# A change to a kernel

A Trainium2 kernel in Tile for eight cores. Each change is traced through the code before it is run; then its result is given, and at the end why.

## The inputs

From the reference program:

~~~python
D_MODEL = 2048
BATCH = 1
SEQ = 256
DEPTH = 1
N_META = 16
CHUNK = 64
MIX_WIDTH = D_MODEL
GLA_WIDTH = MIX_WIDTH // 2
POOL_WIDTH = MIX_WIDTH - GLA_WIDTH
GLA_HEADS = 4
GLA_DV = GLA_WIDTH // GLA_HEADS
GLA_DK = GLA_DV // 2
GLA_KW = GLA_HEADS * GLA_DK
GATE_RANK = 16
GATE_TAU = 16.0
POOL_WINDOWS = (2, 4, 8, 16)
POOL_GROUPS = len(POOL_WINDOWS)
POOL_GC = POOL_WIDTH // POOL_GROUPS
D_FF = 4 * D_MODEL
EPS = 1e-6
SPLIT_POINTS = (
    GLA_KW,
    2 * GLA_KW,
    2 * GLA_KW + GLA_WIDTH,
    2 * GLA_KW + 2 * GLA_WIDTH,
    2 * GLA_KW + 2 * GLA_WIDTH + GATE_RANK,
)
D_IN = 2 * GLA_KW + 2 * GLA_WIDTH + GATE_RANK + POOL_WIDTH
kernel_name = "hybrid_gla_multiscale_pool_meta"
_drawn_inputs = setup_float32
def setup_float32(seed: int = 0) -> dict:
    key = jax.random.key(0)
    ks = jax.random.split(key, 16)
    f32 = jnp.float32
    nrm = lambda k, shape, s: jax.random.normal(k, shape, f32) * s
    return {
        "x": nrm(ks[0], (BATCH, SEQ, D_MODEL), 1.0),
        "meta_tokens": nrm(ks[1], (N_META, D_MODEL), 1.0),
        "norm1_w": 1.0 + nrm(ks[2], (DEPTH, D_MODEL), 0.02),
        "w_in": nrm(ks[3], (DEPTH, D_MODEL, D_IN), D_MODEL ** -0.5),
        "gate_w2": nrm(ks[4], (DEPTH, GATE_RANK, GLA_KW), GATE_RANK ** -0.5),
        "gate_b": nrm(ks[5], (DEPTH, GLA_KW), 0.1),
        "gla_norm_w": 1.0 + nrm(ks[6], (DEPTH, GLA_DV), 0.02),
        "pool_w": nrm(ks[7], (DEPTH, POOL_GROUPS, POOL_GC, POOL_GC), POOL_GC ** -0.5),
        "pool_scale": 1.0 + nrm(ks[8], (DEPTH, POOL_WIDTH), 0.1),
        "w_out": nrm(ks[9], (DEPTH, MIX_WIDTH, D_MODEL), MIX_WIDTH ** -0.5),
        "norm2_w": 1.0 + nrm(ks[10], (DEPTH, D_MODEL), 0.02),
        "mlp_w1": nrm(ks[11], (DEPTH, D_MODEL, D_FF), D_MODEL ** -0.5),
        "mlp_w2": nrm(ks[12], (DEPTH, D_FF, D_MODEL), D_FF ** -0.5),
        "final_norm_w": 1.0 + nrm(ks[13], (D_MODEL,), 0.02),
    }
def setup_float32(seed=0):
    import zlib
    import numpy as np
    out = dict(_drawn_inputs(seed))
    spreads = {}
    factors = {'norm1_w': 3.012,
     'gate_b': 3.486,
     'gla_norm_w': 20.308,
     'norm2_w': 10.806,
     'final_norm_w': 21.343,
     'pool_scale': 3.202}
    for name, (base, spread) in spreads.items():
        noise = np.random.default_rng([zlib.crc32(name.encode()), seed]).standard_normal(out[name].shape)
        drawn = base * np.exp(spread * noise) if base else spread * noise
        out[name] = __import__('jax').numpy.asarray(drawn.astype(out[name].dtype))
    for name, factor in factors.items():
        out[name] = (out[name] * factor).astype(out[name].dtype)
    return out
def setup_inputs():
    return {k: jnp.asarray(v).astype(jnp.bfloat16) for k, v in setup_float32(0).items()}
~~~

## The kernel

This version passes the check below.

~~~python
import math
import ml_dtypes
import numpy as np
from concourse import mybir, bass
F32 = mybir.dt.float32
BF = mybir.dt.bfloat16
I32 = mybir.dt.int32
ALU = mybir.AluOpType
ACTF = mybir.ActivationFunctionType
AX = mybir.AxisListType
GROUPS = [list(range(8))]
EPS = 1e-6
D = 2048
KT = 16
def input_shard_spec():
    ax = ("core_a", "core_b", "hbm")
    head = ("core_a", "core_b")
    return {
        "gate_w2": (None, None, head),
        "gate_b": (None, head),
        "gla_norm_w": (None, "hbm"),
        "pool_w": (None, head, "hbm", None),
        "pool_scale": (None, head),
        "w_out": (None, None, ax),
        "norm2_w": (None, ax),
        "mlp_w1": (None, None, ax),
        "mlp_w2": (None, ax, None),
        "final_norm_w": (ax,),
    }
def _tables():
    per = np.zeros((8, 128, 258), np.float32)
    per16 = np.zeros((8, 16, 128), np.float32)
    for pid in range(8):
        w = (2, 4, 8, 16)[pid // 2]
        cur = np.zeros((128, 128), np.float32)
        prev = np.zeros((128, 128), np.float32)
        for t in range(128):
            for u in range(t - w + 1, t + 1):
                if u >= 0:
                    cur[u, t] += 1.0 / w
                else:
                    prev[128 + u, t] += 1.0 / w
            cur[t, t] -= 1.0
        per[pid, :, 0:128] = cur
        per[pid, :, 128:256] = prev
        per[pid, :, 256 + pid // 4] = 1.0
        per16[pid] = prev[112:128]
    return per.astype(ml_dtypes.bfloat16), per16.astype(ml_dtypes.bfloat16)
def kernel(tc, ins, outs):
    nc = tc.nc
    x, meta, w_in = ins["x"], ins["meta_tokens"], ins["w_in"]
    out = outs[0]
    per_np, per16_np = _tables()
    p_tab = nc.inline_tensor(per_np, name="core_table")
    p16_tab = nc.inline_tensor(per16_np, name="meta_table")
    from contextlib import ExitStack
    with ExitStack() as es:
        W = es.enter_context(tc.sbuf_pool(name="w", bufs=1))
        psT = es.enter_context(tc.psum_pool(name="psT", bufs=4))
        psA = es.enter_context(tc.psum_pool(name="psA", bufs=4))
        def sb(shape, dt, name, tag=None):
            return W.tile(shape, dt, name=name, tag=tag or name)
        def ptf(shape, name):
            return psT.tile(shape, F32, name=name, tag="T")
        def pt(shape, dt, name):
            return psT.tile(shape, dt, name=name, tag="T")
        def pa(shape, name):
            return psA.tile(shape, F32, name=name, tag="A")
        PIECES = [[(0, 64), (64, 64), (128, 64), (192, 64)], [(0, 64), (64, 64), (128, 64), (192, 32), (224, 32)]]
        C0 = 192
        NR = [144, 128]
        COL = [0, 144]
        KORD = [4, 5, 6, 7, 8, 9, 10, 11, 0, 1, 2, 3, 12, 13, 14, 15]
        poolG = [[sb([128, 8, 128], BF, f"poolG{b}_{h}") for h in range(2)] for b in range(2)]
        glaG = [sb([128, 8, 130], BF, f"glaG{b}") for b in range(2)]
        hG = [[sb([128, 8, 128 + 2 * h], BF, f"hG{b}_{h}") for h in range(2)] for b in range(2)]
        rG = [[sb([128, 8, n], BF, f"rG{b}_{j}") for j, (_, n) in enumerate(PIECES[b])] for b in range(2)]
        fG = [[sb([128, 8, C0], BF, f"fGa{b}"), sb([128, 8, 260 - C0], BF, f"fGb{b}")] for b in range(2)]
        pP = [sb([128, 16, NR[b]], BF, f"pP{b}") for b in range(2)]
        rA = [sb([128, 8, NR[b]], BF, f"rA{b}") for b in range(2)]
        rB = [sb([128, 8, NR[b]], BF, f"rB{b}") for b in range(2)]
        wgs = sb([128, 32], BF, "wgs")
        wgG = sb([128, 8, 32], BF, "wgG")
        wg = wgG[:].rearrange("p r (j c) -> p (r j) c", j=2)
        shared = [t[:] for t in [wgG] + rA + rB + poolG[0] + poolG[1] + glaG + hG[0] + hG[1] + rG[0] + rG[1] + fG[0] + fG[1]]
        cc = es.enter_context(tc.collective(replica_groups=GROUPS, shared_outs=shared, sems=28))
        es.enter_context(tc.manual_schedule())
        sems = list(cc.sems)
        def gather(dst, src):
            s = sems.pop()
            inc = cc.remote_dma_broadcast_einops(dst[:].bitcast(I32), src[:].bitcast(I32), remote_sem=s, repeat="R p f -> S p R f")
            cc.wait_inc(s, inc, acquire=[dst[:]])
        def a2a(dst, src):
            s = sems.pop()
            inc = cc.remote_dma_broadcast_einops(dst[:], src, remote_sem=s, rearrange="R p S c -> S p R c")
            cc.wait_inc(s, inc, acquire=[dst[:]])
        AHEAD = 4
        stream = []
        todo = []
        def after(d, inst, why):
            tc.add_manual_dep(d.ins, inst.ins.name, mybir.DependencyInfo(mybir.DependencyClass.Sync, mybir.DependencyReason.DATA), reason=why)
        def feed(upto, held_by=None):
            while len(stream) < upto and todo:
                out_, in_ = todo.pop(0)
                d = nc.sync.dma_start(out=out_, in_=in_)
                if held_by is not None:
                    after(d, held_by, "exchange first")
                    held_by = None
                if len(stream) >= AHEAD:
                    after(d, stream[-AHEAD], "pace")
                stream.append(d)
        xb = [sb([128, D], BF, f"x{b}") for b in range(2)]
        xm8 = sb([128, 256], BF, "xm8")
        n1r = sb([16, 128], BF, "n1r")
        win = sb([128, KT, 512], BF, "win")
        gw2 = sb([16, 128], BF, "gw2")
        gbr = sb([1, 128], BF, "gbr")
        vecs = sb([5, 128], BF, "vecs")
        ptab = sb([128, 258], BF, "ptab")
        tprev16 = sb([16, 128], BF, "ptab16")
        pw = sb([128, 256], BF, "pw")
        wv = w_in[0].rearrange("(k p) c -> p k c", p=128)
        for hf in range(2):
            nc.scalar.dma_start(out=xb[0][:, hf * 1024:hf * 1024 + 1024], in_=x[0, 0:128, hf * 1024:hf * 1024 + 1024])
        nc.scalar.dma_start(out=xm8[:], in_=meta[:, :].rearrange("r (c f) -> (r c) f", f=256))
        nc.sync.dma_start(out=n1r[:], in_=ins["norm1_w"][0, :].rearrange("(k p) -> k p", p=128))
        nc.scalar.preload_act_table_set("natural_log_exp_and_others")
        pid = nc.sync.partition_id()
        col = pid * 512 + (pid + 2) // 8 * 16
        def load_win(k0, k1):
            return nc.sync.dma_start(out=win[:, k0:k1, :], in_=wv[:, k0:k1, bass.ds(col, 512)])
        nc.sync.dma_start(out=wgs[:].rearrange("p (j c) -> p j c", j=2), in_=wv[:, bass.ds(pid * 2, 2), 3072:3088])
        load_win(0, 3)
        load_win(3, 6)
        wo = sb([128, 16, 256], BF, "wo")
        wov = ins["w_out"][0].rearrange("(k p) c -> p k c", p=128)
        xr = sb([128, 2, 256], BF, "xr")
        fnw = sb([128, 256], BF, "fnw")
        fnws = sb([128, 256], F32, "fnws")
        w1 = [sb([128, KT, 256], BF, f"w1_{i}") for i in range(4)]
        w1v = ins["mlp_w1"][0].rearrange("(k p) c -> p k c", p=128)
        w2 = [sb([128, 2, D], BF, f"w2_{i}") for i in range(2)]
        w2v = ins["mlp_w2"][0].rearrange("(m p) c -> p m c", p=128)
        def load_w2(i, dst):
            for m in range(2):
                for c in range(0, D, 1024):
                    todo.append((dst[:, m, c:c + 1024], w2v[:, 2 * i + m, c:c + 1024]))
        xrv = x[0].rearrange("(b p) c -> p b c", p=128)[:, :, bass.ds(pid * 256, 256)]
        for k in (0, 4, 8, 12):
            todo.append((wo[:, k:k + 4], wov[:, k:k + 4]))
            if k == 0:
                todo.append((xr[:, 0], xrv[:, 0]))
        for i in range(4):
            for k in range(0, KT, 4):
                if i == 1 and k == 8:
                    todo.append((xr[:, 1], xrv[:, 1]))
                todo.append((w1[i][:, k:k + 4], w1v[:, k:k + 4, i * 256:(i + 1) * 256]))
        load_w2(0, w2[0])
        ident_t = sb([128, 128], BF, "ident")
        ident = ident_t[:]
        nc.gpsimd.memset(ident, 0.0)
        nc.gpsimd.affine_select(out=ident, in_=ident, compare_op=ALU.not_equal, fill=1.0, base=0, pattern=[[-1, 128]], channel_multiplier=1)
        zero = sb([128, 256], BF, "zero")
        nc.vector.memset(zero[:], 0.0)
        def warm(n, into=None):
            ps = pt([128, 256], F32, "warm")[:] if into is None else into
            for _ in range(n):
                nc.tensor.matmul(ps, zero[:, 0:128], zero[:, 0:ps.shape[1]], start=True, stop=True)
        onesf = sb([128, 128], F32, "onesf")
        nc.gpsimd.memset(onesf[:], 1.0)
        onesb = sb([128, 272], BF, "onesb")
        nc.gpsimd.memset(onesb[:], 1.0)
        epsb = {}
        for n_ in (256, D):
            epsb[n_] = sb([128, 1], F32, f"eps{n_}")
            nc.gpsimd.memset(epsb[n_][:], n_ * EPS)
        sT = [sb([128, 128], BF, f"sT{b}") for b in range(2)]
        for b in range(2):
            nc.gpsimd.memset(sT[b][:], 0.0)
        identf = sb([128, 128], F32, "identf")
        causal = sb([128, 128], I32, "causal")
        sel8 = sb([128, 16], F32, "sel8")
        nc.gpsimd.memset(sel8[:], 1.0)
        nc.gpsimd.affine_select(out=sel8[:], in_=sel8[:], compare_op=ALU.is_ge, fill=0.0, base=0, pattern=[[-8, 16]], channel_multiplier=1)
        nc.gpsimd.affine_select(out=sel8[:], in_=sel8[:], compare_op=ALU.is_ge, fill=0.0, base=7, pattern=[[8, 16]], channel_multiplier=-1)
        nc.gpsimd.tensor_copy(identf[:], ident)
        nc.gpsimd.memset(causal[:], 1)
        nc.gpsimd.affine_select(out=causal[:], in_=causal[:], compare_op=ALU.is_ge, fill=0.0, base=0, pattern=[[1, 128]], channel_multiplier=-1)
        b80 = sb([128, 1], F32, "b80")
        gather(wgG, wgs)
        sent = nc.gpsimd.memset(b80[:], 80.0)
        after(load_win(6, 9), sent, "exchange first")
        nc.sync.dma_start(out=gw2[:], in_=ins["gate_w2"][0, :, :])
        nc.sync.dma_start(out=gbr[:], in_=ins["gate_b"][:, :])
        load_win(9, 12)
        load_win(12, 14)
        load_win(14, 16)
        nc.sync.dma_start(out=ptab[:], in_=p_tab[bass.ds(pid, 1), :, :].rearrange("a p c -> p (a c)"))
        nc.sync.dma_start(out=tprev16[:], in_=p16_tab[bass.ds(pid, 1), :, :].rearrange("a p c -> p (a c)"))
        nc.sync.dma_start(out=vecs[0:1, :], in_=ins["gla_norm_w"][:, :])
        nc.sync.dma_start(out=vecs[1:3, :], in_=ins["pool_scale"][0, :].rearrange("(a p) -> a p", p=128))
        nc.sync.dma_start(out=vecs[3:5, :], in_=ins["norm2_w"][0, :].rearrange("(a p) -> a p", p=128))
        for hf in range(2):
            nc.sync.dma_start(out=xb[1][:, hf * 1024:hf * 1024 + 1024], in_=x[0, 128:256, hf * 1024:hf * 1024 + 1024])
        nc.sync.dma_start(out=pw[:], in_=ins["pool_w"][0, 0, :, :])
        tcur, tprev = ptab[:, 0:128], ptab[:, 128:256]
        flags = sb([128, 2], F32, "flags")
        mIb = [sb([128, 128], BF, f"mI{i}") for i in range(2)]
        mI = [t[:] for t in mIb]
        def half_selectors():
            nc.gpsimd.tensor_copy(flags[:], ptab[:, 256:258])
            for i in range(2):
                nc.gpsimd.tensor_scalar(out=mI[i], in0=ident, scalar1=flags[:, i:i + 1], scalar2=None, op0=ALU.mult)
        def vec_cols(src, n, name, scale=1.0):
            ps = pt([128, 16], BF, "psvec")
            nc.tensor.transpose(ps[:, 0:n], src[0:n, :], ident[0:n, 0:n])
            t = sb([128, n], F32, name)
            nc.vector.tensor_scalar(out=t[:], in0=ps[:, 0:n], scalar1=scale, scalar2=None, op0=ALU.mult)
            return t
        xT = sb([128, KT, 272], BF, "xT")
        junk = sb([128, D], BF, "junk")
        R = sb([128, 272], F32, "R")
        rm = sb([16, 1], F32, "rm")
        def rsq(dst, src, n):
            nc.scalar.activation(dst, src, ACTF.Ln, bias=epsb[n][0:dst.shape[0], :])
            nc.scalar.activation(dst, dst, ACTF.Exp, scale=-0.5)
        def trans_q(b, k0):
            ps = pt([128, 4, 128], BF, "psx")
            for k in range(4):
                nc.tensor.transpose(ps[:, k, :], xb[b][:, (k0 + k) * 128:(k0 + k + 1) * 128], ident)
            return ps
        def trans_x(b, half):
            ps = pt([128, 8, 128], BF, "psx")
            for k8 in range(8):
                k = half * 8 + k8
                nc.tensor.transpose(ps[:, k8, :], xb[b][:, k * 128:(k + 1) * 128], ident)
            return ps
        def evac_x(b, half, ps, act=False, q=None, eng=nc.vector):
            c0 = 16 + 128 * b
            if q is not None:
                k0 = 8 * half + 4 * q
                eng.tensor_tensor(out=xT[:, k0:k0 + 4, c0:c0 + 128], in0=ps[:, 4 * q:4 * q + 4],
                                        in1=n1[:, k0:k0 + 4].unsqueeze(2).to_broadcast([128, 4, 128]), op=ALU.mult)
            elif act:
                for k8 in range(8):
                    nc.scalar.activation(xT[:, 8 * half + k8, c0:c0 + 128], ps[:, k8, :], ACTF.Copy, scale=n1[:, 8 * half + k8:8 * half + k8 + 1])
            else:
                nc.vector.tensor_tensor(out=xT[:, 8 * half:8 * half + 8, c0:c0 + 128], in0=ps[:],
                                        in1=n1[:, 8 * half:8 * half + 8].unsqueeze(2).to_broadcast([128, 8, 128]), op=ALU.mult)
        ss = sb([128, 2], F32, "ss")
        rs = sb([128, 2], F32, "rs")
        ssm = sb([128, 1], F32, "ssm")
        rstd = [rs[:, b:b + 1] for b in range(2)]
        ssh = sb([128, 3], F32, "ssh")
        def stats(b):
            if b == 0:
                nc.scalar.activation(junk[:], xb[b][:], ACTF.Square, accum_out=ss[:, b:b + 1])
            else:
                nc.scalar.activation(junk[:, 0:1024], xb[1][:, 0:1024], ACTF.Square, accum_out=ssh[:, 0:1])
        def stats_dve(i):
            cs = slice(1024 + 512 * i, 1536 + 512 * i)
            nc.vector.scalar_tensor_tensor(out=junk[:, cs], in0=xb[1][:, cs], scalar=1.0, in1=xb[1][:, cs],
                                           op0=ALU.mult, op1=ALU.mult, accum_out=ssh[:, 1 + i:2 + i])
        def stats_meta():
            psz = pt([16, 1], F32, "psz")
            nc.tensor.matmul(psz[:], sel8[:], ssm[:], start=True, stop=True)
            return psz
        def make_R(b):
            c0, n = ((0, 16), (16, 128), (144, 128))[b]
            make_R_copy(b, make_R_mm(b))
        def make_R_mm(b):
            c0, n = ((0, 16), (16, 128), (144, 128))[b]
            ps = ptf([128, 128], "psR")
            r = rm[:] if b == 0 else rstd[b - 1]
            nc.tensor.matmul(ps[:, 0:n], r.to_broadcast([n, 128]), identf[0:n, 0:n], start=True, stop=True)
            return ps
        def make_R_copy(b, ps):
            c0, n = ((0, 16), (16, 128), (144, 128))[b]
            nc.vector.tensor_copy(R[:, c0:c0 + n], ps[:, 0:n])
        COL = [0, 144]
        def proj_mm(ps, b, blk, k0, k1):
            n, c0 = NR[b], COL[b]
            order = range(KT) if b == 0 else KORD
            for k in order[k0:k1]:
                nc.tensor.matmul(ps, win[:, k, blk * 128:blk * 128 + 128], xT[:, k, c0:c0 + n], start=(k == order[0]), stop=(k == order[-1]))
        def put_proj(b, t, ps, nb, act):
            dst = pP[b][:].rearrange("p (h i d) c -> p i h d c", h=2, d=2)[:, :, :, 0, :]
            src = ps.unsqueeze(2).to_broadcast([128, nb, 2, NR[b]])
            (nc.scalar.copy if act else nc.vector.tensor_copy)(dst[:, t * nb:(t + 1) * nb], src)
        def send_proj(b, act):
            pay = pP[b]
            a2a(rB[b], pay[:].rearrange("p (s two) c -> p s two c", two=2)[:, :, 0, :])
            two = pay[:, 0:8, :].rearrange("p (i d) c -> p i d c", d=2)
            last = (nc.scalar.copy if act else nc.vector.tensor_copy)(two[:, :, 1, :], two[:, :, 0, :])
            a2a(rA[b], pay[:, 0:8, :])
            return last
        nat_m = sb([16, 256], BF, "nat_m")
        nat = [sb([128, 256], BF, f"nat{b}") for b in range(2)]
        def natural_mm(b, meta_rows=False, pool=None):
            o = 0 if meta_rows else NR[b] - 128
            n = 16 if meta_rows else 128
            ps = (pool or pa)([n, 2, 128], "psn")
            for vi in range(2):
                for i in range(2):
                    nc.tensor.matmul(ps[:, vi, :], rB[b][:, 2 + 4 * vi + i, o:o + n], mI[i], start=(i == 0), stop=(i == 1))
            return ps[:].rearrange("p a c -> p (a c)")
        LNQS = -0.5 * math.log(128.0)
        EQ2 = sb([128, 256], F32, "EQ")
        EK2 = sb([128, 256], F32, "EK")
        EQ = [EQ2[:, 128 * b:128 * b + 128] for b in range(2)]
        EK = [EK2[:, 128 * b:128 * b + 128] for b in range(2)]
        sc = sb([128, 4], F32, "sc")
        bias = sb([128, 4], F32, "bias")
        Em = sb([128, 16], F32, "Em")
        gT = sb([16, 272], BF, "gT")
        glr_m = sb([16, 16], BF, "glr_m")
        glr = sb([128, 2, 16], BF, "glr")
        psgl = {}
        def gate_proj(g, k0=0, k1=KT):
            n, c0 = (16, 0) if g == 0 else (128, 128 * g - 112)
            if k0 == 0:
                psgl[g] = pt([128, 16], F32, "psgl")
            for k in range(k0, k1):
                nc.tensor.matmul(psgl[g][0:n, :], xT[:, k, c0:c0 + n], wg[:, k, :], start=(k == 0), stop=(k == KT - 1))
        def gate_low(b):
            if b == 1:
                nc.scalar.activation(glr[:, b, :], psgl[1 + b][:], ACTF.Copy, scale=rstd[b])
            else:
                nc.vector.tensor_scalar(out=glr[:, b, :], in0=psgl[1 + b][:], scalar1=rstd[b], scalar2=None, op0=ALU.mult)
            if b == 0:
                nc.vector.tensor_scalar(out=glr_m[:], in0=psgl[0][0:16, :], scalar1=rm[:], scalar2=None, op0=ALU.mult)
        def gate_in(b):
            ps = (psT if b == 0 else psA).tile([16, 144], BF, name="psgT", tag="T" if b == 0 else "A")
            nc.tensor.transpose(ps[:, 16:144], glr[:, b, :], ident)
            if b == 0:
                nc.tensor.transpose(ps[:, 0:16], glr_m[:], ident[0:16, 0:16])
            lo = 16 * b
            nc.vector.tensor_copy(gT[:, COL[b]:COL[b] + NR[b]], ps[:, lo:144])
        ab = sb([128, 272], F32, "ab")
        mn = sb([128, 272], F32, "mn")
        G = sb([128, 272], F32, "G")
        E = sb([128, 2, 256], F32, "E")
        def gates(b):
            cs = slice(COL[b], COL[b] + NR[b])
            pg = (ptf if b == 0 else pa)([128, 144], "pg")[:, 0:NR[b]]
            nc.tensor.matmul(pg, gw2[:], gT[:, cs], start=True, stop=False)
            nc.tensor.matmul(pg, gbr[:], onesb[0:1, 0:NR[b]], start=False, stop=True)
            nc.scalar.activation(ab[:, cs], pg, ACTF.Abs)
            nc.vector.tensor_scalar(out=mn[:, cs], in0=pg, scalar1=0.0, scalar2=None, op0=ALU.min)
            if b == 0:
                gates_ln(b)
        def gates_ln(b):
            cs = slice(COL[b], COL[b] + NR[b])
            nc.scalar.activation(ab[:, cs], ab[:, cs], ACTF.Exp, scale=-1.0)
            nc.scalar.activation(ab[:, cs], ab[:, cs], ACTF.Ln, bias=1.0)
        def cumulate(b):
            cs = slice(COL[b], COL[b] + NR[b])
            nc.vector.tensor_tensor_scan(out=G[:, cs], data0=mn[:, cs], data1=ab[:, cs],
                                         initial=0.0 if b == 0 else G[:, 143:144], op0=ALU.add, op1=ALU.subtract)
        def decays(b):
            r0, r1, g0 = G[:, 79:80], G[:, 207:208], G[:, 15:16]
            r = (r0, r1)[b]
            nc.vector.tensor_scalar(out=bias[:, 2 * b:2 * b + 1], in0=r, scalar1=1.0 / 16, scalar2=None, op0=ALU.mult)
            nc.vector.tensor_scalar(out=bias[:, 2 * b + 1:2 * b + 2], in0=r, scalar1=-1.0 / 16, scalar2=LNQS, op0=ALU.mult, op1=ALU.add)
            if b == 0:
                nc.gpsimd.tensor_tensor(out=sc[:, 0:1], in0=r0, in1=g0, op=ALU.subtract)
                nc.gpsimd.tensor_scalar(out=Em[:], in0=G[:, 0:16], scalar1=g0, scalar2=None, op0=ALU.subtract)
            else:
                nc.gpsimd.tensor_tensor(out=sc[:, 1:2], in0=r1, in1=r0, op=ALU.subtract)
                nc.gpsimd.tensor_tensor(out=sc[:, 2:3], in0=r1, in1=g0, op=ALU.subtract)
        def expo(b):
            rows = slice(16 + 128 * b, 144 + 128 * b)
            es = slice(128 * b, 128 * b + 128)
            nc.scalar.activation(E[:, 1, es], G[:, rows], ACTF.Exp, scale=-1.0 / 16, bias=bias[:, 2 * b:2 * b + 1])
            nc.scalar.activation(E[:, 0, es], G[:, rows], ACTF.Exp, scale=1.0 / 16, bias=bias[:, 2 * b + 1:2 * b + 2])
            if b == 0:
                nc.scalar.activation(Em[:], Em[:], ACTF.Exp, scale=-1.0 / 16)
                nc.scalar.activation(sc[:, 0:1], sc[:, 0:1], ACTF.Exp, scale=1.0 / 16)
            else:
                nc.scalar.activation(sc[:, 1:3], sc[:, 1:3], ACTF.Exp, scale=1.0 / 16)
        def expo_rows(b):
            rows = slice(16 + 128 * b, 144 + 128 * b)
            es = slice(128 * b, 128 * b + 128)
            nc.vector.tensor_tensor(out=EK[b], in0=E[:, 1, es], in1=R[:, rows], op=ALU.mult)
            nc.vector.tensor_tensor(out=EQ[b], in0=E[:, 0, es], in1=R[:, rows], op=ALU.mult)
            if b == 0:
                nc.gpsimd.tensor_tensor(out=Em[:], in0=Em[:], in1=R[:, 0:16], op=ALU.mult)
        ppay = [[sb([128, 128], BF, f"ppay{b}_{h}") for h in range(2)] for b in range(2)]
        cv = [sb([128, 128], BF, f"cv{b}") for b in range(2)]
        def pool_conv(b):
            ps = pt([128, 128], F32, "psc")
            if b == 0:
                nc.tensor.matmul(ps[:], nat_m[:, 128:256], tprev16, start=True, stop=False)
            else:
                nc.tensor.matmul(ps[:], nat[0][:, 128:256], tprev, start=True, stop=False)
            nc.tensor.matmul(ps[:], nat[b][:, 128:256], tcur, start=False, stop=True)
            nc.scalar.copy(cv[b][:], ps[:])
        def pool_mm(b):
            ps2 = [(pa if b == 0 and dh == 0 else ptf)([128, 128], "psp") for dh in range(2)]
            for dh in range(2):
                nc.tensor.matmul(ps2[dh][:], pw[:, dh * 128:(dh + 1) * 128], cv[b][:], start=True, stop=True)
            return ps2
        gpay = [sb([128, 130], BF, f"gpay{b}") for b in range(2)]
        S0 = sb([128, 128], F32, "S0")
        ki = [sb([128, 128], BF, f"ki{b}") for b in range(2)]
        qd = [sb([128, 128], BF, f"qd{b}") for b in range(2)]
        Sb = [sb([128, 128], BF, f"Sb{b}") for b in range(2)]
        ke = sb([128, 16], BF, "ke")
        keT = sb([16, 128], BF, "keT")
        kn = sb([128, 128], BF, "kn")
        rr = [sb([128, 128], F32, f"rr{b}") for b in range(2)]
        er = [sb([128, 128], F32, f"er{b}") for b in range(2)]
        o2 = [sb([128, 128], BF, f"o2{b}") for b in range(2)]
        def keys(b):
            o = NR[b] - 128
            eng = nc.gpsimd if b == 0 else nc.vector
            if b == 0:
                eng.tensor_tensor(out=ke[:], in0=rA[0][:, 1, 0:16], in1=Em[:], op=ALU.mult)
            eng.tensor_tensor(out=ki[b][:], in0=rA[b][:, 1, o:o + 128], in1=EK[b], op=ALU.mult)
            eng.tensor_tensor(out=qd[b][:], in0=rA[b][:, 0, o:o + 128], in1=EQ[b], op=ALU.mult)
        def scores(b):
            pss = pt([128, 128], F32, "pss")
            nc.tensor.matmul(pss[:], ki[b][:], qd[b][:], start=True, stop=True)
            return pss
        def mask(b, pss):
            nc.vector.copy_predicated(sT[b][:], causal[:], pss[:])
        def meta_keys():
            ps = pt([16, 128], BF, "pske")
            nc.tensor.transpose(ps[:], ke[:], ident)
            return ps
        def meta_state():
            ps0 = pa([128, 128], "ps0")
            nc.tensor.matmul(ps0[:], keT[:], nat_m[:, 0:128], start=True, stop=True)
            nc.scalar.activation(Sb[0][:], ps0[:], ACTF.Copy, scale=sc[:, 0:1])
            return ps0
        def gla_o(b):
            pso = pa([128, 128], "pso")
            nc.tensor.matmul(pso[:], nat[b][:, 0:128], sT[b][:], start=True, stop=False)
            nc.tensor.matmul(pso[:], Sb[b][:], qd[b][:], start=False, stop=True)
            return pso
        Sd = sb([128, 128], F32, "Sd")
        def block_keys():
            pskn = pt([128, 128], BF, "pskn")
            nc.tensor.transpose(pskn[:], ki[0][:], ident)
            nc.vector.tensor_copy(kn[:], pskn[:])
        def block_state():
            psd = pt([128, 128], F32, "psd")
            nc.tensor.matmul(psd[:], kn[:], nat[0][:, 0:128], start=True, stop=True)
            nc.scalar.copy(Sd[:], psd[:])
        def next_state():
            nc.vector.scalar_tensor_tensor(out=Sb[1][:], in0=Sd[:], scalar=sc[:, 1:2], in1=S0[:], op0=ALU.mult, op1=ALU.add)
        def r_mm(b, pool=None):
            o = NR[b] - 128
            psr = (pool or pa)([128, 128], "psr")
            for i in range(2):
                nc.tensor.matmul(psr[:], mI[i], rB[b][:, 4 + i, o:o + 128], start=(i == 0), stop=(i == 1))
            return psr
        def sig_max(b):
            nc.vector.tensor_scalar(out=er[b][:], in0=rr[b][:], scalar1=-80.0, scalar2=None, op0=ALU.max)
        def sig_exp(b):
            nc.scalar.activation(er[b][:], er[b][:], ACTF.Exp, scale=-1.0)
        def sig_inv(b):
            nc.scalar.activation(er[b][:], er[b][:], ACTF.Ln, bias=1.0)
            nc.scalar.activation(er[b][:], er[b][:], ACTF.Exp, scale=-1.0)
        def natural(b):
            pool = None if b == 0 else ptf
            psr = r_mm(b, pool)
            psn = natural_mm(b, pool=pool)
            nc.vector.tensor_tensor(out=rr[b][:], in0=psr[:], in1=R[:, 16 + 128 * b:144 + 128 * b], op=ALU.mult)
            if b == 1:
                return psn
            nc.vector.tensor_scalar(out=nat[b][:], in0=psn, scalar1=rstd[b], scalar2=None, op0=ALU.mult)
        def send_mix(b, pso, ps2, fill):
            nc.scalar.activation(o2[b][:], pso[:], ACTF.Square)
            nc.vector.scalar_tensor_tensor(out=rr[b][:], in0=rr[b][:], scalar=glaw[:], in1=er[b][:], op0=ALU.mult, op1=ALU.mult)
            nc.vector.tensor_tensor(out=gpay[b][:, 0:128], in0=pso[:], in1=rr[b][:], op=ALU.mult)
            fill()
            pq = pt([128, 1], F32, "pq")
            nc.tensor.matmul(pq[:], o2[b][:], onesb[:, 0:1], start=True, stop=True)
            nc.vector.tensor_copy(gpay[b][:, 128:130].bitcast(F32), pq[:])
            gather(glaG[b], gpay[b])
            nc.scalar.activation(ppay[b][1][:], ps2[1][:], ACTF.Copy, scale=vc[:, 2:3])
            gather(poolG[b][1], ppay[b][1])
            last = nc.vector.tensor_scalar(out=ppay[b][0][:], in0=ps2[0][:], scalar1=vc[:, 1:2], scalar2=None, op0=ALU.mult)
            gather(poolG[b][0], ppay[b][0])
            return last
        hres = [sb([128, 256], F32, f"hres{b}") for b in range(2)]
        hpay = [[sb([128, 128 + 2 * h], BF, f"hpay{b}_{h}") for h in range(2)] for b in range(2)]
        ysb = [sb([128, 4, 128], BF, f"ysum{h}") for h in range(2)]
        hb = [sb([128, 256], BF, f"hb{b}") for b in range(2)]
        jk = [sb([128, 256], BF, f"jk{b}") for b in range(2)]
        ha = [sb([128, 256], F32, f"ha{b}") for b in range(2)]
        rh = [sb([128, 4], F32, f"rh{b}") for b in range(2)]
        def pool_sum(b, dh):
            pv = poolG[b][dh][:].rearrange("p (g j) c -> p g j c", j=2)
            nc.vector.tensor_tensor(out=ysb[dh][:], in0=pv[:, :, 0, :], in1=pv[:, :, 1, :], op=ALU.add)
        def wout_pool(b, then=lambda: None, mid=lambda: None):
            h = hres[b]
            psp = (pa if b == 0 else ptf)([128, 256], "psp2")
            for dh in (1, 0):
                if dh == 0:
                    mid()
                for g in range(4):
                    nc.tensor.matmul(psp[:], ysb[dh][:, g, :], wo[:, 8 + 2 * g + dh, :], start=(dh == 1 and g == 0), stop=(dh == 0 and g == 3))
            nc.vector.tensor_tensor(out=hb[b][:], in0=psp[:], in1=h[:], op=ALU.add)
            then()
            last = send_h(b)
            return last, psp
        def residual(b, psp):
            nc.vector.tensor_tensor(out=hres[b][:], in0=psp[:], in1=hres[b][:], op=ALU.add)
        def head_rstd(b):
            ssg = glaG[b][:, :, 128:130].bitcast(F32).rearrange("p (h j) c -> p h (j c)", j=2)
            nc.vector.tensor_tensor(out=rh[b][:], in0=ssg[:, :, 0], in1=ssg[:, :, 1], op=ALU.add)
            rsq(rh[b][:], rh[b][:], 256)
        def wout_gla(b):
            wout_gla_sum(b, wout_gla_mm(b))
        def wout_gla_mm(b):
            ph = []
            for hd in range(4):
                ph.append((pa if hd < 2 else ptf)([128, 256], "ph"))
                for j in range(2):
                    r = hd * 2 + j
                    nc.tensor.matmul(ph[hd][:], glaG[b][:, r, 0:128], wo[:, r, :], start=(j == 0), stop=(j == 1))
            return ph
        def wout_gla_sum(b, ph, mid=lambda: None, act=lambda: None):
            h = hres[b]
            nc.scalar.activation(ha[b][:], ph[1][:], ACTF.Copy, scale=rh[b][:, 1:2])
            act()
            nc.vector.scalar_tensor_tensor(out=h[:], in0=ph[0][:], scalar=rh[b][:, 0:1], in1=xr[:, b, :], op0=ALU.mult, op1=ALU.add)
            pool_sum(b, 1)
            pool_sum(b, 0)
            for hd in (2, 3):
                nc.vector.scalar_tensor_tensor(out=h[:], in0=ph[hd][:], scalar=rh[b][:, hd:hd + 1], in1=h[:], op0=ALU.mult, op1=ALU.add)
                if hd == 2:
                    mid()
            nc.vector.tensor_tensor(out=h[:], in0=h[:], in1=ha[b][:], op=ALU.add)
        hq = sb([128, 256], F32, "hq")
        hc = sb([128, 256], F32, "hc", tag="junk")
        def wout_gla_tree(b, ph):
            h = hres[b]
            nc.scalar.activation(ha[b][:], ph[1][:], ACTF.Copy, scale=rh[b][:, 1:2])
            nc.scalar.activation(hc[:], ph[2][:], ACTF.Copy, scale=rh[b][:, 2:3])
            nc.vector.scalar_tensor_tensor(out=h[:], in0=ph[0][:], scalar=rh[b][:, 0:1], in1=xr[:, b, :], op0=ALU.mult, op1=ALU.add)
            nc.gpsimd.tensor_tensor(out=hc[:], in0=hc[:], in1=h[:], op=ALU.add)
            pool_sum(b, 1)
            nc.vector.scalar_tensor_tensor(out=hq[:], in0=ph[3][:], scalar=rh[b][:, 3:4], in1=ha[b][:], op0=ALU.mult, op1=ALU.add)
            pool_sum(b, 0)
            nc.vector.tensor_tensor(out=h[:], in0=hc[:], in1=hq[:], op=ALU.add)
        def send_h(b):
            ps = pt([128, 2, 128], BF, "pth")
            for ct in range(2):
                nc.tensor.transpose(ps[:, ct, :], hb[b][:, ct * 128:(ct + 1) * 128], ident)
            nc.scalar.activation(jk[b][:], hb[b][:], ACTF.Square, accum_out=hpay[b][1][:, 128:130].bitcast(F32))
            for ct in range(2):
                last = nc.vector.tensor_scalar(out=hpay[b][ct][:, 0:128], in0=ps[:, ct, :], scalar1=vc[:, 3 + ct:4 + ct], scalar2=None, op0=ALU.mult)
                gather(hG[b][ct], hpay[b][ct])
            return last
        aTb = sb([128, 2, 8, 128], BF, "aT")
        aT = [aTb[:, b] for b in range(2)]
        r2 = [sb([128, 1], F32, f"r2_{b}") for b in range(2)]
        def mlp_scale(b):
            if True:
                nc.vector.tensor_reduce(out=r2[b][:], in_=hG[b][1][:, :, 128:130].bitcast(F32).rearrange("p r c -> p (r c)"), axis=AX.X, op=ALU.add)
                nc.vector.tensor_scalar(out=r2[b][:], in0=r2[b][:], scalar1=1.0 / D, scalar2=EPS, op0=ALU.mult, op1=ALU.add)
                nc.vector.reciprocal(r2[b][:], r2[b][:])
        psu = {}
        def mlp1(b, mps, pool=None, part=None, defer=False):
            for mp in mps:
                if part in (None, 0):
                    psu[0] = (pool or pa)([128, 2, 128], "psu")
                ps = psu[0]
                for m2 in range(2):
                    if part is not None and part // 2 != m2:
                        continue
                    for k in range(KT) if part is None else range(part % 2 * 8, part % 2 * 8 + 8):
                        r, ct = (k % 8, k // 8) if mp == 0 else (k // 2, k % 2)
                        nc.tensor.matmul(ps[:, m2, :], w1[mp][:, 2 * r + ct, m2 * 128:(m2 + 1) * 128],
                                         hG[b][ct][:, r, 0:128], start=(k == 0), stop=(k == KT - 1))
                if part not in (None, 3):
                    continue
                if defer:
                    psu[1] = (b, mp, ps)
                else:
                    mlp1_evac(b, mp, ps)
        def mlp1_evac(b, mp, ps, up=None):
            up = up or mlp1_relu(b, mp, ps)
            nc.vector.tensor_tensor(out=aT[b][:, 2 * mp:2 * mp + 2, :], in0=up[:], in1=ps[:], op=ALU.mult)
        def mlp1_relu(b, mp, ps):
            if True:
                up = sb([128, 2, 128], BF, f"up{b}_{mp}", tag=f"up{mp % 2}")
                nc.scalar.activation(up[:], ps[:], ACTF.Relu)
                return up
        def w2r(m, piece):
            c0, n = piece
            return w2[m // 2][:, m % 2, :].rearrange("p (s c) -> p s c", s=8)[:, :, c0:c0 + n]
        def send_y(b, j, ps, act):
            pay = sb([128, 8, PIECES[b][j][1]], BF, f"mp{b}_{j}")
            if act:
                nc.scalar.activation(pay[:], ps[:], ACTF.Copy, scale=r2[b][:])
            else:
                nc.vector.tensor_scalar(out=pay[:], in0=ps[:], scalar1=r2[b][:], scalar2=None, op0=ALU.mult)
            a2a(rG[b][j], pay[:])
        pm = []
        def mlp2_stream(b, m0, m1):
            if m0 == 0:
                pm.extend(pa([128, 8, 64], "psm2") for _ in range(4))
            for m in range(m0, m1):
                for j in range(4):
                    nc.tensor.matmul(pm[j][:], aT[b][:, m, :], w2r(m, PIECES[b][j]), start=(m == 0), stop=(m == 7))
        def mlp2_piece(b, j, act):
            ps = pt([128, 8, PIECES[b][j][1]], F32, "psm3")
            for m in range(8):
                nc.tensor.matmul(ps[:], aT[b][:, m, :], w2r(m, PIECES[b][j]), start=(m == 0), stop=(m == 7))
            send_y(b, j, ps, act)
        y = [sb([128, 256], F32, f"y{b}") for b in range(2)]
        fpay = [[sb([128, C0], BF, f"fpa{b}"), sb([128, 260 - C0], BF, f"fpb{b}")] for b in range(2)]
        psy = {}
        ysum = [sb([128, 256], F32, f"ys{b}") for b in range(2)]
        def sum_piece(b, j, pe=False):
            c0, n = PIECES[b][j]
            if not pe:
                nc.vector.tensor_reduce(out=ysum[b][:, c0:c0 + n], in_=rG[b][j][:].rearrange("p r c -> p c r"), axis=AX.X, op=ALU.add)
                src = ysum[b][:, c0:c0 + n]
            else:
                ps = pa([128, n], "psy")
                for r in range(8):
                    nc.tensor.matmul(ps[:], ident, rG[b][j][:, r, :], start=(r == 0), stop=(r == 7))
                src = ps[:]
            nc.vector.tensor_tensor(out=y[b][:, c0:c0 + n], in0=src, in1=hres[b][:, c0:c0 + n], op=ALU.add)
        def send_f(b, part):
            c0, c1 = (0, C0) if part == 0 else (C0, 256)
            n = c1 - c0
            jk = sb([128, n], BF, f"jf{b}_{part}")
            nc.scalar.activation(jk[:], y[b][:, c0:c1], ACTF.Square,
                                 accum_out=fpay[b][1][:, 256 - C0 + 2 * part:256 - C0 + 2 * part + 2].bitcast(F32))
            last = nc.vector.tensor_tensor(out=fpay[b][part][:, 0:n], in0=y[b][:, c0:c1], in1=fnws[:, c0:c1], op=ALU.mult)
            gather(fG[b][part], fpay[b][part])
            return last
        r3 = [sb([128, 1], F32, f"r3_{b}") for b in range(2)]
        ot = {}
        def final_rstd(b):
            nc.vector.tensor_reduce(out=r3[b][:], in_=fG[b][1][:, :, 256 - C0:260 - C0].bitcast(F32), axis=AX.XY, op=ALU.add)
            rsq(r3[b][:], r3[b][:], D)
            ot[b] = sb([128, 8, 256], BF, f"ot{b}", tag=f"x{b}")
        def final_scale(b, r0, r1, act):
            nc.vector.tensor_scalar(out=ot[b][:, r0:r1, 0:C0], in0=fG[b][0][:, r0:r1, :], scalar1=r3[b][:], scalar2=None, op0=ALU.mult)
            if act:
                nc.scalar.activation(ot[b][:, r0:r1, C0:256], fG[b][1][:, r0:r1, 0:256 - C0], ACTF.Copy, scale=r3[b][:])
            else:
                nc.vector.tensor_scalar(out=ot[b][:, r0:r1, C0:256], in0=fG[b][1][:, r0:r1, 0:256 - C0], scalar1=r3[b][:], scalar2=None, op0=ALU.mult)
        def final_store(b, r0, r1):
            return nc.sync.dma_start(out=out[0, b * 128:(b + 1) * 128, r0 * 256:r1 * 256].rearrange("p (r c) -> p r c", c=256), in_=ot[b][:, r0:r1, :])
        warm(11)
        n1 = vec_cols(n1r, 16, "n1", D ** 0.5)
        tq = [trans_q(0, 0), trans_q(0, 4)]
        psm = pa([128, 2, 128], "psm")[:].bitcast(BF)[:, :, 0:128]
        for h in range(2):
            nc.tensor.transpose(psm[:, h, :], xm8[:, h * 128:(h + 1) * 128], ident)
        tq += [trans_q(0, 8), trans_q(0, 12)]
        def evac_q(q):
            nc.vector.tensor_tensor(out=xT[:, 4 * q:4 * q + 4, 16:144], in0=tq[q][:],
                                    in1=n1[:, 4 * q:4 * q + 4].unsqueeze(2).to_broadcast([128, 4, 128]), op=ALU.mult)
        evac_q(0)
        mview = xT[:, :, 0:16].rearrange("p (c h) r -> p h c r", h=2)
        nview = n1[:].rearrange("p (c h) -> p h c", h=2).unsqueeze(3).to_broadcast([128, 2, 8, 16])
        for h in range(2):
            nc.vector.tensor_tensor(out=mview[:, h], in0=psm[:, h, :].rearrange("p (r c) -> p c r", c=8), in1=nview[:, h], op=ALU.mult)
        for q in range(1, 4):
            evac_q(q)
        nc.scalar.activation(junk[:, 0:256], xm8[:], ACTF.Square, accum_out=ssm[:])
        stats(0)
        rsq(rs[:, 0:1], ss[:, 0:1], D)
        pp0 = [pa([128, 1, 144], "pst")[:] for _ in range(4)]
        def proj0(k0, k1):
            for k in range(k0, k1):
                for blk in range(4):
                    proj_mm(pp0[blk][:, 0], 0, blk, k, k + 1)
        def proj1(blk, k0=0, k1=KT):
            if blk == 1 and k0 == 0:
                pp1[1] = pa([128, 1, 128], "pst")[:]
            proj_mm(pp1[min(blk, 2)][:, max(blk - 2, 0)], 1, blk, k0, k1)
        warm(2, pp0[0][:, 0])
        proj0(0, 3)
        for k0, k1 in ((0, 12), (12, 16)):
            for g in (1, 0):
                gate_proj(g, k0, k1)
        psz = stats_meta()
        rsq(rm[:], psz[:], D)
        gate_low(0)
        proj0(3, 6)
        gate_in(0)
        proj0(6, 9)
        gates(0)
        proj0(9, 14)
        cumulate(0)
        half_selectors()
        decays(0)
        for blk in range(4):
            proj_mm(pp0[blk][:, 0], 0, blk, 14, 16)
        feed(2)
        for t in range(4):
            put_proj(0, t, pp0[t], 1, t % 2 == 0)
        sent = send_proj(0, False)
        feed(7, sent)
        make_R(1)
        make_R(0)
        expo(0)
        expo_rows(0)
        t2 = trans_x(1, 0)
        t3 = trans_x(1, 1)
        vc_ps = pt([128, 16], BF, "psvec")
        nc.tensor.transpose(vc_ps[:, 0:5], vecs[0:5, :], ident[0:5, 0:5])
        vc = sb([128, 5], F32, "vc")
        glaw = sb([128, 1], F32, "glaw")
        nc.vector.tensor_copy(vc[:], vc_ps[:, 0:5])
        nc.vector.tensor_scalar(out=glaw[:], in0=vc[:, 0:1], scalar1=16.0, scalar2=None, op0=ALU.mult)
        evac_x(1, 1, t3, q=0)
        for k in range(4, 8):
            nc.scalar.activation(xT[:, k, 144:272], t2[:, k, :], ACTF.Copy, scale=n1[:, k:k + 1])
        pp1 = [pa([128, 1, 128], "pst")[:], None, pt([128, 2, 128], F32, "pst")[:]]
        warm(4)
        natural(0)
        psm_ = natural_mm(0, True)
        sig_max(0)
        sig_exp(0)
        sig_inv(0)
        keys(0)
        nc.vector.tensor_scalar(out=nat_m[:], in0=psm_, scalar1=rm[:], scalar2=None, op0=ALU.mult)
        pske = meta_keys()
        nc.vector.tensor_copy(keT[:], pske[:])
        proj1(0, 0, 8)
        ps0 = meta_state()
        pss = scores(0)
        evac_x(1, 0, t2, q=0)
        mask(0, pss)
        pool_conv(0)
        proj1(2, 0, 6)
        pso = gla_o(0)
        ps2 = pool_mm(0)
        last = send_mix(0, pso, ps2, lambda: (proj1(2, 6, 8), proj1(0, 8, 12)))
        nc.scalar.copy(S0[:], ps0[:])
        feed(11, last)
        block_keys()
        evac_x(1, 1, t3, q=1)
        proj1(2, 8, 12)
        proj1(1, 0, 12)
        stats(1)
        stats_dve(0)
        head_rstd(0)
        stats_dve(1)
        nc.vector.tensor_reduce(out=ss[:, 1:2], in_=ssh[:], axis=AX.X, op=ALU.add)
        proj1(0, 12, 16)
        put_proj(1, 0, pp1[0], 1, True)
        rsq(rs[:, 1:2], ss[:, 1:2], D)
        gate_proj(2)
        gate_low(1)
        ph0 = wout_gla_mm(0)
        proj1(1, 12, 16)
        proj1(2, 12, 16)
        proj1(3, 0, 4)
        wout_gla_sum(0, ph0, lambda: gate_in(1), lambda: put_proj(1, 1, pp1[1], 1, True))
        proj1(3, 4, 16)
        put_proj(1, 1, pp1[2], 2, True)
        sent = send_proj(1, False)
        psR = []
        sent, psp = wout_pool(0, lambda: (gates(1), gates_ln(1), psR.append(make_R_mm(2))))
        cumulate(1)
        make_R_copy(2, psR[0])
        feed(15, sent)
        decays(1)
        psn1 = natural(1)
        block_state()
        expo(1)
        nc.vector.tensor_tensor(out=EK[1], in0=E[:, 1, 128:256], in1=R[:, 144:272], op=ALU.mult)
        sig_max(1)
        nc.vector.tensor_tensor(out=EQ[1], in0=E[:, 0, 128:256], in1=R[:, 144:272], op=ALU.mult)
        nc.scalar.activation(nat[1][:], psn1, ACTF.Copy, scale=rstd[1])
        sig_exp(1)
        nc.gpsimd.tensor_scalar(out=S0[:], in0=S0[:], scalar1=sc[:, 2:3], scalar2=None, op0=ALU.mult)
        w2b = sb([128, 4, D], BF, "w2b", tag="win")
        for i in range(2):
            w2.append(w2b[:, 2 * i:2 * i + 2])
        ready = [(mp, m2, k) for mp in range(2) for m2 in range(2) for k in range(KT)]
        ready += [(2, m2, k) for k0, k1 in ((0, 8), (8, 12), (12, 16)) for m2 in range(2) for k in range(k0, k1)]
        up_next = []
        def fill(n):
            for _ in range(min(n, len(ready))):
                mp, m2, k = ready.pop(0)
                if k == 0 and mp < 2 and m2 == 0:
                    t = pa([128, 2, 128], "psu")
                    psu[0], psu[1] = t[:, 0, :], t[:, 1, :]
                    psu[2] = t[:]
                elif k == 0 and mp == 2:
                    psu[m2] = pa([128, 128], "psu")[:]
                r, ct = (k % 8, k // 8) if mp == 0 else (k // 2, k % 2)
                nc.tensor.matmul(psu[m2], w1[mp][:, 2 * r + ct, m2 * 128:(m2 + 1) * 128],
                                 hG[0][ct][:, r, 0:128], start=(k == 0), stop=(k == KT - 1))
                if m2 == 1 and k == KT - 1:
                    up_next.append((mp, psu[2] if mp < 2 else [psu[0], psu[1]]))
        def evac_halves(b, mp, ps):
            up = sb([128, 2, 128], BF, f"up{b}_{mp}", tag=f"up{mp % 2}")
            for m2 in range(2):
                nc.scalar.activation(up[:, m2, :], ps[m2], ACTF.Relu)
            for m2 in range(2):
                nc.vector.tensor_tensor(out=aT[b][:, 2 * mp + m2, :], in0=up[:, m2, :], in1=ps[m2], op=ALU.mult)
        def flush():
            while up_next:
                mp, ps = up_next.pop(0)
                if mp < 2:
                    mlp1_evac(0, mp, ps)
                else:
                    evac_halves(0, mp, ps)
        warm(5)
        keys(1)
        fill(16)
        pss = scores(1)
        sig_inv(1)
        next_state()
        mask(1, pss)
        pool_conv(1)
        fill(8)
        pso = gla_o(1)
        ps2 = pool_mm(1)
        sent = send_mix(1, pso, ps2, lambda: fill(6))
        residual(0, psp)
        feed(19, sent)
        fill(2)
        flush()
        fill(26)
        head_rstd(1)
        ph1 = wout_gla_mm(1)
        wout_gla_tree(1, ph1)
        fill(8)
        sent, psp = wout_pool(1, lambda: fill(10), lambda: fill(2))
        flush()
        residual(1, psp)
        for i in range(1, 4):
            load_w2(i, w2[i])
        todo.append((fnw[:], ins["final_norm_w"][:].partition_broadcast(128)))
        feed(99, sent)
        fill(99)
        flush()
        mlp_scale(0)
        pu = [ptf([128, 128], "psu") for _ in range(2)]
        for ct in range(2):
            for m2 in range(2):
                for r in range(8):
                    nc.tensor.matmul(pu[m2][:], w1[0][:, 2 * r + ct, m2 * 128:(m2 + 1) * 128], hG[1][ct][:, r, 0:128],
                                     start=(ct == 0 and r == 0), stop=(ct == 1 and r == 7))
        evac_halves(1, 0, [t[:] for t in pu])
        mlp1(1, [1, 2], ptf)
        mlp_scale(1)
        mlp1(0, [3])
        mlp1(1, [3], ptf)
        nc.vector.tensor_scalar(out=fnws[:], in0=fnw[:], scalar1=D ** 0.5, scalar2=None, op0=ALU.mult)
        mlp2_stream(0, 0, 8)
        for j in range(4):
            send_y(0, j, pm[j], j % 2 == 0)
        mlp2_piece(1, 0, True)
        for j in range(4):
            sum_piece(0, j)
        send_f(0, 0)
        send_f(0, 1)
        mlp2_piece(1, 1, False)
        sum_piece(1, 0)
        mlp2_piece(1, 2, True)
        final_rstd(0)
        sum_piece(1, 1)
        mlp2_piece(1, 3, True)
        mlp2_piece(1, 4, False)
        sum_piece(1, 2, True)
        send_f(1, 0)
        for h in range(2):
            final_scale(0, 4 * h, 4 * h + 4, True)
        sum_piece(1, 3, True)
        sum_piece(1, 4, True)
        last = send_f(1, 1)
        for h in range(2):
            d = final_store(0, 4 * h, 4 * h + 4)
            after(d, last, "exchange first")
        final_rstd(1)
        for h in range(4):
            final_scale(1, 2 * h, 2 * h + 2, True)
            final_store(1, 2 * h, 2 * h + 2)
~~~

## The check

Each version is built for the chip and then run in the instruction-level simulator with its race detector on. The run must end, and the outputs must be finite and agree with the reference within bounds. A version can fail by a data race, a semaphore race, a deadlock, NaN or inf, wrong values, a read of memory that it has not written, or a refusal by the build. The simulator fills memory that was never written with NaN and refuses most reads of bytes that still belong to an earlier tile. Tile gives a tile its slot at its first write; tiles of one tag take their slots in the order in which the code first writes them, while other ready work may be reordered; a deadlock over slots is found when the kernel is built.

## Change 1, to the kernel above

~~~diff
--- before.py
+++ after.py
@@ -538,13 +538,13 @@
         hc = sb([128, 256], F32, "hc", tag="junk")
         def wout_gla_tree(b, ph):
             h = hres[b]
+            nc.scalar.activation(hc[:], ph[2][:], ACTF.Copy, scale=rh[b][:, 2:3])
             nc.scalar.activation(ha[b][:], ph[1][:], ACTF.Copy, scale=rh[b][:, 1:2])
-            nc.scalar.activation(hc[:], ph[2][:], ACTF.Copy, scale=rh[b][:, 2:3])
             nc.vector.scalar_tensor_tensor(out=h[:], in0=ph[0][:], scalar=rh[b][:, 0:1], in1=xr[:, b, :], op0=ALU.mult, op1=ALU.add)
             nc.gpsimd.tensor_tensor(out=hc[:], in0=hc[:], in1=h[:], op=ALU.add)
             pool_sum(b, 1)
+            pool_sum(b, 0)
             nc.vector.scalar_tensor_tensor(out=hq[:], in0=ph[3][:], scalar=rh[b][:, 3:4], in1=ha[b][:], op0=ALU.mult, op1=ALU.add)
-            pool_sum(b, 0)
             nc.vector.tensor_tensor(out=h[:], in0=hc[:], in1=hq[:], op=ALU.add)
         def send_h(b):
             ps = pt([128, 2, 128], BF, "pth")
@@ -782,6 +782,7 @@
             w2.append(w2b[:, 2 * i:2 * i + 2])
         ready = [(mp, m2, k) for mp in range(2) for m2 in range(2) for k in range(KT)]
         ready += [(2, m2, k) for k0, k1 in ((0, 8), (8, 12), (12, 16)) for m2 in range(2) for k in range(k0, k1)]
+        ready += [(3, m2, k) for k0, k1 in ((0, 4), (4, 16)) for m2 in range(2) for k in range(k0, k1)]
         up_next = []
         def fill(n):
             for _ in range(min(n, len(ready))):
@@ -790,7 +791,7 @@
                     t = pa([128, 2, 128], "psu")
                     psu[0], psu[1] = t[:, 0, :], t[:, 1, :]
                     psu[2] = t[:]
-                elif k == 0 and mp == 2:
+                elif k == 0 and mp >= 2:
                     psu[m2] = pa([128, 128], "psu")[:]
                 r, ct = (k % 8, k // 8) if mp == 0 else (k // 2, k % 2)
                 nc.tensor.matmul(psu[m2], w1[mp][:, 2 * r + ct, m2 * 128:(m2 + 1) * 128],
@@ -812,13 +813,13 @@
                     evac_halves(0, mp, ps)
         warm(5)
         keys(1)
-        fill(16)
+        fill(12)
         pss = scores(1)
         sig_inv(1)
         next_state()
         mask(1, pss)
         pool_conv(1)
-        fill(8)
+        fill(5)
         pso = gla_o(1)
         ps2 = pool_mm(1)
         sent = send_mix(1, pso, ps2, lambda: fill(6))
@@ -831,14 +832,14 @@
         ph1 = wout_gla_mm(1)
         wout_gla_tree(1, ph1)
         fill(8)
-        sent, psp = wout_pool(1, lambda: fill(10), lambda: fill(2))
+        sent, psp = wout_pool(1, lambda: fill(10))
         flush()
         residual(1, psp)
         for i in range(1, 4):
             load_w2(i, w2[i])
         todo.append((fnw[:], ins["final_norm_w"][:].partition_broadcast(128)))
         feed(99, sent)
-        fill(99)
+        fill(len(ready) - 24)
         flush()
         mlp_scale(0)
         pu = [ptf([128, 128], "psu") for _ in range(2)]
@@ -850,7 +851,8 @@
         evac_halves(1, 0, [t[:] for t in pu])
         mlp1(1, [1, 2], ptf)
         mlp_scale(1)
-        mlp1(0, [3])
+        fill(24)
+        flush()
         mlp1(1, [3], ptf)
         nc.vector.tensor_scalar(out=fnws[:], in0=fnw[:], scalar1=D ** 0.5, scalar2=None, op0=ALU.mult)
         mlp2_stream(0, 0, 8)
~~~

### Trace

1. The diff, hunk by hunk.
- `wout_gla_tree`: the ScalarE copies into `hc` and `ha` swap. `pool_sum(b, 0)` moves ahead of the VectorE write of `hq`. Buffers: `hc` (tag `junk`), `ha[1]`, `hq`, `ysb[0]`, and PSUM tiles `ph[1]`, `ph[2]`.
- `ready` gains 32 items for `mp == 3`: four k per half, then twelve k per half.
- In `fill`, the per-half allocation now covers `mp >= 2`, with tag `A` and names `psu[0]`, `psu[1]`.
- `fill(16)` becomes `fill(12)`, and `fill(8)` becomes `fill(5)`.
- `wout_pool(1, ...)` loses its `mid` fill of 2.
- `fill(99)` becomes `fill(len(ready) - 24)`.
- `mlp1(0, [3])` becomes `fill(24)` and `flush()`, placed after `mlp1(1, [1, 2], ptf)` and `mlp_scale(1)`.

2. `wout_gla_tree`. `hc` is written by `nc.scalar.activation(hc[:], ph[2][:], ...)` and read by the GpSimd add, which also needs `h`. That add still follows both writers in the code. `hq` needs `ha[b]` and `ph[3]`; its line stays after the `ha` write and before `in0=hc[:], in1=hq[:]`. `pool_sum(b, 0)` writes `ysb[0]`, last read by the matmuls of `wout_pool(0)`, earlier in the code, and tracked by tile. `hc` takes the slot of `junk`, whose last writers are `stats(1)` and `stats_dve(1)`. The GpSimd add has only SBUF operands, so the bar on PSUM for GpSimd does not touch it. This hunk only reorders independent work.

3. The fill counter. The list holds 64 items for mp 0 and 1, 32 for mp 2, and 32 for mp 3, 128 in all. The calls give 12, 17, 23 (inside `send_mix`), 25 (`fill(2)`), then `flush()`, 51 (`fill(26)`), 59 (`fill(8)`), 69 (`fill(10)` in `then`), then `flush()`. `len(ready)` is now 59, so `fill(35)` reaches 104. Items 97 to 104 are mp 3, k 0..3, for both halves. The remaining 24 are k 4..15 of half 0 and then of half 1, which matches `fill(24)`.

4. Is a slot of tag `A` short because mp 0 is no longer complete at the first `flush()`? Before the change the count there was 16+8+6+2 = 32, so mp 0 was evacuated; now it is 25 and `up_next` is empty. The mp 0 tile is first written by item 1 and the mp 1 tile by item 33, inside `fill(26)`. Both stay held until the flush after `wout_pool(1, ...)`. `pso` is a third holder and is done after `send_mix`. `wout_gla_mm(1)` adds `ph[0]` and `ph[1]`: four held.
Item 65, in the `fill(10)`, is the first write of the mp 2 half 0 tile and needs a fifth. `ph[0]` and `ph[1]` have their last reads in `wout_gla_tree`, which waits for no later matmul, so a slot comes free from them.
If a slot were instead handed out strictly in rotation, the turn would fall on the mp 0 tile. Its evacuation stands behind `send_h(1)` on VectorE, and the transposes of `send_h(1)` stand behind item 65 on TensorE: a cycle. Allocation comes from free slots, so this is a residual risk and not a finding.

5. The later `A` tiles. Item 73 is the first write of mp 2 half 1; the flush before `fill(35)` reads the mp 0 and mp 1 tiles for the last time. Items 97 and 101 open the two mp 3 tiles beside the two mp 2 tiles: four in total. The flush after item 104 evacuates mp 2 only. No fifth is asked for.

6. Do the two open mp 3 groups survive until `fill(24)`? Each half has a PSUM tile of its own, hence its own bank, and `start=(k == 0)` appears once in each. By the Trainium skill's PSUM page, a `first_mm` clears only the bank and quadrants it writes, so intervening groups in other banks leave the bits of these two alone. In hardware terms the pause is sound.

7. Do the names survive? `fill` reaches its output through the dictionary: `nc.tensor.matmul(psu[m2], ...)`. At item 97 `psu[0]` is bound to `pa([128, 128], "psu")[:]`, and at item 101 `psu[1]` likewise. Before `fill(24)` the code runs `mlp1(1, [1, 2], ptf)`. In it `part` is None, so for each mp:
`if part in (None, 0): psu[0] = (pool or pa)([128, 2, 128], "psu")`.
The same dictionary is written. After mp 1 and mp 2 of block 1, `psu[0]` is the `T` tile of shape [128, 2, 128] that held block 1's mp 2. `psu[1]` is changed only under `defer`, so it still names the right half. Is `psu[0]` rebound before use? Item 105 is `(3, 0, 4)`; the allocation branch requires `k == 0`, so no.

8. What item 105 issues. The output is `psu[0]`, a whole tile with free shape 2 x 128 = 256 columns. The weights are `w1[3][:, 2*2+0, 0:128]`, [128, 128]. The moving operand is `hG[0][0][:, 2, 0:128]`, 128 columns. By the Trainium skill's TensorE page a matmul gives `lhsT.T @ rhs`, one output column per moving column, so 128 columns cannot fill an output of 256. A tile without `[:]` is accepted as an operand elsewhere (`tprev16`), so the missing slice is no excuse; the shape is. In every other matmul of the kernel the output columns equal the moving ones: `pm[j][:]` is [8, 64] against `w2r` [8, 64].

9. Further down the same path, item 128 appends `[psu[0], psu[1]]`, and `evac_halves(0, 3, ...)` issues `nc.scalar.activation(up[:, 0, :], ps[0], ACTF.Relu)`: output [128, 128], input [128, 2, 128]. The multiply then takes `up[:, 0, :]` and `ps[0]` with the same mismatch. Three instruction kinds would have to let unequal shapes through.

10. What if none of them checked? The k 4..15 products of block 0 would be added with `start=False` onto block 1's mp 2 sums, and the k 0..3 sums in the original half 0 tile would never be read. `aT[0][:, 6, :]` would be wrong and would reach every output row of block 0. No branch of this path yields right values.

11. Remaining places. `mlp_scale(1)` reads only `hG[1][1]` and is independent. `mlp1(1, [3], ptf)` rebinds `psu[0]` before its own use. `mlp2_stream(0, 0, 8)` still follows the write of `aT[0]` in the code.

12. Weighing. The rebinding in step 7 is certain on every schedule, since it happens while the instructions are being created. The first consequence is a matmul whose output has 256 columns for 128 moving ones, followed by elementwise operations of unequal shape. A shape check meets that before scheduling or any simulation, ahead of the slot question in step 4. The forecast is a refusal by the build; wrong values are the alternative should the shapes go unchecked.

Verdict before the run: the build refuses it (chance of passing: 2 in 100).

### Result

The version was refused by the build.

~~~text
AssertionError: matmul output free dimension mismatch: expected 128 (rhs free dimension), but got 256
~~~

## Trying a fix

Step 7 found this fault: `mlp1(1, [1, 2], ptf)` rebinds `psu[0]` while `fill` has its mp 3 group open. The message's 256 is that tile's 2 x 128 columns, and 128 is the moving operand's. `mlp1` needs keys of its own, including its unused `defer` write to `psu[1]`.

~~~diff
--- before.py
+++ after.py
@@ -568,6 +568,6 @@
             for mp in mps:
                 if part in (None, 0):
-                    psu[0] = (pool or pa)([128, 2, 128], "psu")
-                ps = psu[0]
+                    psu[3] = (pool or pa)([128, 2, 128], "psu")
+                ps = psu[3]
                 for m2 in range(2):
                     if part is not None and part // 2 != m2:
@@ -580,5 +580,5 @@
                     continue
                 if defer:
-                    psu[1] = (b, mp, ps)
+                    psu[4] = (b, mp, ps)
                 else:
                     mlp1_evac(b, mp, ps)
~~~

`fill` alone now writes keys 0 to 2, so items 105 to 128 reach the tiles opened at items 97 and 101, and `evac_halves` gets two [128, 128] operands. The four `A` tiles then open are all the tag has, and the flush after `fill(24)` releases the last two for `mlp2_stream`. The remaining risk is item 65, which needs the slot of `ph[0]` or `ph[1]` while mp 0 and mp 1 are held; their readers stand earlier, so a pass is likely. Chance of passing: 86 in 100.

The patched version passed the check.

The patched version passes, though it was not run on a chip. It cures the fault: `fill` resumes on its own tiles, with no order added and no part of the change given up. The pass does not prove the rename of the `defer` key, which this fault did not need, because no printed call sets `defer`, nor any hunk of the change alone. No other printed place needs mending.

## Why change 1 failed

The rule is of names: `psu[m2]` is looked up as each matmul is created, so a paused group goes on in its own tile only while nothing rebinds that key. The sharing of `psu` comes from the code, and the rule of equal columns from the message. Before change 1, `fill(99)` emptied `ready` before any later `mlp1` call, so sharing the dictionary was harmless.

On a chip. The build refuses this version, so no program exists and nothing reaches a chip.

The trace in hindsight. The forecast was right. Step 7 decided it by finding the rebinding, and step 8 derived the sizes. The recount in step 3 holds.

Step 11 is false in "reads only `hG[1][1]`": `mlp_scale(1)` also reads `r2[1]`, which it has just written; its independence stands.

Step 4's slot doubt is settled: the patched version keeps change 1's allocations in the same order and builds. Its build also clears step 5, and its pass clears steps 2 and 6 in the simulator. Step 10's wrong values were not run. Its "added" is false for the first half of that tile: by the Trainium skill's PSUM page, the `start=True` matmul of the second half in `mlp1` cleared the written-bits of the whole bank, so the first resumed product would overwrite the first half's sums. The products of k 0..3 would still be missing, so the values would be wrong all the same.

Step 2's list of the last writers of `junk` leaves out `stats_dve(0)`, which wrote columns 1024 to 1535; its conclusion stands.

Step 4 weighed strict rotation as a residual risk, and miscounted it. The tag `A` tiles run mp 0, `pso`, mp 1, `ph[0]`, `ph[1]`, mp 2 half 0, so with four slots in turn `ph[1]` would already fall on the mp 0 tile and item 65 on that of `pso`. Its list of holders also omits the `psp2` tile of `wout_pool(0)`, held until `residual(0, psp)`. In code order the last reads of `pso` stand before item 33 opens the mp 1 tile, so those two need not be held together. Step 12 guessed that a shape check comes first, and the message confirms it.

To carry over. When a change pauses a partly issued accumulation group and resumes it after other helper calls, check that no helper in between rebinds the Python name or dictionary key holding its PSUM tile.
